# A change to a kernel

A Trainium2 kernel in Tile. Each change is traced through the code before it is run; then its result is given, and at the end why.

## The inputs

From the reference program:

~~~python
D_MODEL = 2048
BATCH = 1
SEQ = 256
DEPTH = 2
MEM_LEN = 256
N_HEADS = 12
MIX_WIDTH = 3 * D_MODEL // 4
HEAD_DIM = MIX_WIDTH // N_HEADS
DIFF_QK_DIM = HEAD_DIM // 2
N_KV_HEADS = 4
GQA_GROUP = N_HEADS // N_KV_HEADS
KV_WIDTH = N_KV_HEADS * HEAD_DIM
WINDOW = 128
BLOCK = 128
N_MEM_HEADS = 4
MEM_WIDTH = D_MODEL - MIX_WIDTH
MEM_HEAD_DIM = MEM_WIDTH // N_MEM_HEADS
D_FF = 4 * D_MODEL
N_BUCKETS = 32
MAX_DISTANCE = 128
RMS_EPS = 1e-6
NEG_INF = -1e30
N_LAYERS_A = (DEPTH + 1) // 2
N_LAYERS_B = DEPTH // 2
IN_A = 3 * MIX_WIDTH + MEM_WIDTH
IN_B = MIX_WIDTH + 2 * KV_WIDTH + MEM_WIDTH
kernel_name = "hybrid_diffattn_swa_sink_memxattn_encoder"
_drawn_inputs = setup_inputs
def setup_inputs(seed: int = 0) -> dict:
    key = jax.random.key(seed)
    ks = jax.random.split(key, 26)
    f32 = jnp.float32
    def w(k, shape, fan_in):
        return jax.random.normal(k, shape, f32) * fan_in ** -0.5
    def gain(k, shape):
        return 1.0 + 0.05 * jax.random.normal(k, shape, f32)
    x = jax.random.normal(ks[0], (BATCH, SEQ, D_MODEL), f32)
    mem = jax.random.normal(ks[1], (BATCH, MEM_LEN, D_MODEL), f32)
    offset = jax.random.randint(ks[2], (BATCH, 1), 0, 1024, dtype=jnp.int32)
    positions = offset + jnp.arange(SEQ, dtype=jnp.int32)[None, :]
    return {
        "x": x,
        "mem": mem,
        "positions": positions,
        "rel_bias": 0.5 * jax.random.normal(ks[3], (N_BUCKETS, N_HEADS), f32),
        "norm_attn": gain(ks[4], (DEPTH, D_MODEL)),
        "norm_mem": gain(ks[5], (DEPTH, D_MODEL)),
        "norm_mlp": gain(ks[6], (DEPTH, D_MODEL)),
        "w_in_a": w(ks[7], (N_LAYERS_A, D_MODEL, IN_A), D_MODEL),
        "a_q_norm": gain(ks[8], (N_LAYERS_A, DIFF_QK_DIM)),
        "a_k_norm": gain(ks[9], (N_LAYERS_A, DIFF_QK_DIM)),
        "a_lambda_q1": 0.1 * jax.random.normal(ks[10], (N_LAYERS_A, DIFF_QK_DIM), f32),
        "a_lambda_k1": 0.1 * jax.random.normal(ks[11], (N_LAYERS_A, DIFF_QK_DIM), f32),
        "a_lambda_q2": 0.1 * jax.random.normal(ks[12], (N_LAYERS_A, DIFF_QK_DIM), f32),
        "a_lambda_k2": 0.1 * jax.random.normal(ks[13], (N_LAYERS_A, DIFF_QK_DIM), f32),
        "a_subln": gain(ks[14], (N_LAYERS_A, HEAD_DIM)),
        "w_in_b": w(ks[15], (N_LAYERS_B, D_MODEL, IN_B), D_MODEL),
        "b_q_norm": gain(ks[16], (N_LAYERS_B, HEAD_DIM)),
        "b_k_norm": gain(ks[17], (N_LAYERS_B, HEAD_DIM)),
        "b_sink": 0.5 * jax.random.normal(ks[18], (N_LAYERS_B, N_HEADS), f32),
        "w_mem_kv": w(ks[19], (DEPTH, D_MODEL, 2 * MEM_WIDTH), D_MODEL),
        "m_q_norm": gain(ks[20], (DEPTH, MEM_HEAD_DIM)),
        "m_k_norm": gain(ks[21], (DEPTH, MEM_HEAD_DIM)),
        "w_out": w(ks[22], (DEPTH, MIX_WIDTH + MEM_WIDTH, D_MODEL), MIX_WIDTH + MEM_WIDTH),
        "w_up": w(ks[23], (DEPTH, D_MODEL, D_FF), D_MODEL),
        "w_down": w(ks[24], (DEPTH, D_FF, D_MODEL), D_FF),
    }
def setup_inputs(seed=0):
    import zlib
    import numpy as np
    out = dict(_drawn_inputs(seed))
    spreads = {}
    factors = {'norm_mem': 8.0,
     'a_lambda_q1': 8.0,
     'b_q_norm': 8.0,
     'b_k_norm': 8.0,
     'b_sink': 8.0,
     'm_q_norm': 8.0,
     'm_k_norm': 8.0,
     'a_lambda_q2': 3.134}
    for name, (base, spread) in spreads.items():
        noise = np.random.default_rng([zlib.crc32(name.encode()), seed]).standard_normal(out[name].shape)
        drawn = base * np.exp(spread * noise) if base else spread * noise
        out[name] = __import__('jax').numpy.asarray(drawn.astype(out[name].dtype))
    for name, factor in factors.items():
        out[name] = (out[name] * factor).astype(out[name].dtype)
    return out
~~~

## The kernel

This version passes the check below.

~~~python
import math
from collections import deque
from contextlib import ExitStack
import numpy as np
import concourse.bacc as bacc
import concourse.bass as bass
import concourse.tile as tile
from concourse import mybir
from concourse._compat import with_exitstack
from concourse.bass_utils import run_bass_kernel_spmd
from concourse.masks import make_identity
F32 = mybir.dt.float32
F32R = mybir.dt.float32r
BF16 = mybir.dt.bfloat16
I32 = mybir.dt.int32
AF = mybir.ActivationFunctionType
ALU = mybir.AluOpType
AX = mybir.AxisListType
P = 128
S = 256
D = 2048
KT = D // P
FF = 4 * D
EPS = 1e-6
NEG = -1e30
LOWEST = -3.0e38
GAP = 3
BW = 14
WAIT = 2
AHEAD = 2
WARM = 16
LAM_INIT = 0.8 - 0.6 * math.exp(-0.3 * 0)
G_ATTN, G_MEM, G_MLP = 0, 2 * KT, 4 * KT
G_AQ, G_AK, G_BQ, G_BK = 96, 97, 98, 99
G_MQ, G_MK, G_SUB = 100, 102, 104
NG = 105
R_SINK = 256
NR = 268
@with_exitstack
def trunk(ctx: ExitStack, tc: tile.TileContext, xin, xtok, memin, pos, rel, gcol, rows,
          w_a, w_b, w_mem, w_out, w_up, w_down, out):
    nc = tc.nc
    cp = ctx.enter_context(tc.tile_pool(name="cp", bufs=1))
    wp = ctx.enter_context(tc.tile_pool(name="wp", bufs=4))
    xp = ctx.enter_context(tc.tile_pool(name="xp", bufs=1))
    tp = ctx.enter_context(tc.tile_pool(name="tp", bufs=1))
    pp = ctx.enter_context(tc.tile_pool(name="pp", bufs=4, space=bass.MemoryType.PSUM))
    dp = ctx.enter_context(tc.tile_pool(name="dp", bufs=1, space=bass.MemoryType.DRAM))
    uid = [0]
    def nm(s):
        uid[0] += 1
        return f"{s}{uid[0]}"
    def bank(tag="aux"):
        return pp.tile([P, 512], F32, tag=tag, name=nm(tag))
    def half(tag):
        return xp.tile([P, 2, 256], F32R, tag=tag, name=nm(tag), bufs=16 if tag == "x2" else 12)
    def blk(shape, dt):
        return xp.tile(shape, dt, tag="blk", name=nm("blk"), bufs=10)
    def big(shape):
        return xp.tile(shape, F32, tag="big", name=nm("big"), bufs=1)
    def t2k(shape, dt=F32):
        return tp.tile(shape, dt, tag="t2k", name=nm("t2k"), bufs=6)
    def t1k():
        return tp.tile([P, 256], F32, tag="t1k", name=nm("t1k"), bufs=4)
    def small(n):
        return tp.tile([P, n], F32, tag="sm", name=nm("sm"), bufs=36)
    def as32(t):
        return t.bitcast(F32)
    gc = cp.tile([P, NG], F32, name="gc")
    nc.scalar.dma_start(gc, gcol)
    xt = cp.tile([P, 2, D], F32, name="xt")
    nc.scalar.preload_act_table_set("natural_log_exp_and_others")
    ident = cp.tile([P, P], F32, name="ident")
    make_identity(nc, ident)
    ones = cp.tile([P, P], F32, name="ones")
    nc.vector.memset(ones, 1.0)
    warm = bank()
    for _ in range(WARM):
        nc.tensor.matmul(warm[:, 0:P], lhsT=ones, rhs=ones, start=True, stop=True)
    acc = cp.tile([P, S], F32, name="acc")
    r2 = cp.tile([P, 2], F32, name="r2")
    ssq = cp.tile([P, 2, 4], F32, name="ssq")
    gs = cp.tile([P, 5], F32, name="gs")
    neglam = cp.tile([P, 1], F32, name="neglam")
    rw = cp.tile([P, NR], F32, name="rw")
    def inv_sqrt(dst, src, n):
        y = small(n)
        nc.scalar.activation(y, src, AF.Ln)
        nc.scalar.activation(y, y, AF.Exp, scale=-0.5)
        e = small(n)
        nc.vector.tensor_tensor(e, y, y, op=ALU.mult)
        nc.vector.scalar_tensor_tensor(e, e, -0.5, src, op0=ALU.mult, op1=ALU.mult)
        nc.vector.scalar_tensor_tensor(dst, e, 1.5, y, op0=ALU.add, op1=ALU.mult)
    tasks = []
    clock = [0]
    class Task:
        def __init__(self, stages, after=(), wait=0, gap=GAP, front=False):
            self.stages = deque(stages)
            self.after = list(after)
            self.gap = gap
            self.ready = clock[0] + wait
            tasks.insert(0 if front else len(tasks), self)
        def can(self):
            return all(not t.stages for t in self.after)
        def step(self):
            self.stages.popleft()()
            self.ready = clock[0] + self.gap
            if not self.stages:
                tasks.remove(self)
    def tick(n=1):
        clock[0] += 1
        for _ in range(n):
            for t in tasks:
                if t.ready <= clock[0] and t.can():
                    t.step()
                    break
    def flush():
        while tasks:
            next(t for t in tasks if t.can()).step()
    weights = {"a": w_a, "b": w_b, "mem0": w_mem[0], "mem1": w_mem[1], "out0": w_out[0], "out1": w_out[1],
               "up0": w_up[0], "up1": w_up[1], "down0": w_down[0], "down1": w_down[1]}
    plan = deque()
    def plan_chunks(name, chunks):
        plan.extend((name, c, j) for c in chunks for j in range(8))
    def plan_down(name):
        plan.extend((name, c, j) for h in range(2) for j in range(32) for c in (2 * h, 2 * h + 1))
    plan.extend(("a", c, j) for j in range(8) for c in (6, 0))
    for layer, (name, chunks) in enumerate((("a", (3, 7, 1, 4, 8, 2, 5, 9)), ("b", (3, 4, 0, 1, 2, 5)))):
        plan_chunks(name, chunks)
        plan_chunks(f"mem{layer}", range(2))
        plan_chunks(f"out{layer}", range(4))
        plan_chunks(f"up{layer}", range(16))
        plan_down(f"down{layer}")
    ready = deque()
    behind = [None]
    def fetch_part(key, raw, hi, lo, s):
        name, c, j = key
        behind[0] = nc.sync.dma_start(raw[:, s], weights[name][c, j][:, s])
        nc.scalar.copy(hi[:, s], raw[:, s])
        nc.vector.tensor_tensor(lo[:, s], raw[:, s], as32(hi)[:, s], op=ALU.subtract)
    def new_piece():
        raw = wp.tile([P, 1024], F32, tag="raw", name=nm("raw"))
        hi = wp.tile([P, 1024], F32R, tag="hi", name=nm("hi"))
        lo = wp.tile([P, 1024], F32R, tag="lo", name=nm("lo"))
        return plan.popleft(), raw, hi, lo
    def fetch(n=1, lead=None):
        new = [new_piece() for _ in range(n)]
        for i in range(2 if lead else 1):
            if lead:
                lead(i)
            for p in new:
                fetch_part(*p, slice(i * 512, i * 512 + 512) if lead else slice(0, 1024))
        ready.extend((p[0], p[2], p[3]) for p in new)
    def piece(name, c, j):
        while plan and len(ready) <= AHEAD:
            fetch()
        key, hi, lo = ready.popleft()
        assert key == (name, c, j), (key, name, c, j)
        return hi, lo
    def split_gain(hi, lo, src, g):
        nc.scalar.activation(hi, src, AF.Copy, scale=g)
        nc.vector.scalar_tensor_tensor(lo, src, g, as32(hi), op0=ALU.mult, op1=ALU.subtract)
    def split(hi, lo, src):
        nc.scalar.copy(hi, src)
        nc.vector.tensor_tensor(lo, src, as32(hi), op=ALU.subtract)
    def make_x2(src, g, tag="x2"):
        t = half(tag)
        split_gain(t[:, 0, :], t[:, 1, :], src, g)
        return t
    def add_sq(k, src):
        if k == 0:
            nc.scalar.activation(acc, src, AF.Square)
        else:
            sq = t1k()
            nc.scalar.activation(sq, src, AF.Square)
            nc.gpsimd.tensor_tensor(acc, acc, sq, op=ALU.add)
    def tok_stats(st):
        ps = bank()
        for t in range(2):
            nc.tensor.matmul(ps[:, t:t + 1], lhsT=acc[:, t * P:(t + 1) * P], rhs=ones[:, 0:1], start=True, stop=True)
        e1 = small(2)
        nc.vector.tensor_scalar(e1, ps[:, 0:2], 1.0 / D, EPS, op0=ALU.mult, op1=ALU.add)
        nc.vector.tensor_scalar_mul(st[:, 0:2], e1, EPS)
        inv_sqrt(st[:, 2:4], e1, 2)
    def chunk_sq(c):
        for t in range(2):
            junk = t2k([P, 512])
            nc.scalar.activation(junk, xt[:, t, c * 512:(c + 1) * 512], AF.Square, accum_out=ssq[:, t, c:c + 1])
    def mean_sq():
        e1 = small(2)
        nc.vector.tensor_reduce(e1, ssq, axis=AX.X, op=ALU.add)
        nc.vector.tensor_scalar(e1, e1, 1.0 / D, EPS, op0=ALU.mult, op1=ALU.add)
        return e1
    def row_stats(st):
        e1 = mean_sq()
        nc.vector.tensor_scalar_mul(st[:, 0:2], e1, EPS)
        inv_sqrt(st[:, 2:4], e1, 2)
    def mlp_stats():
        nc.vector.reciprocal(r2, mean_sq())
    def to_features(c, X2, gain, tag):
        def two(i):
            pt = bank(tag)
            for dd in range(2):
                d = 4 * c + 2 * i + dd
                for t in range(2):
                    nc.tensor.transpose(out=pt[:, dd * S + t * P:dd * S + (t + 1) * P], in_=xt[:, t, d * P:(d + 1) * P], identity=ident)
            for dd in range(2):
                d = 4 * c + 2 * i + dd
                X2[d] = make_x2(pt[:, dd * S:(dd + 1) * S], gc[:, gain + d:gain + d + 1])
        return Task([lambda: two(0), lambda: two(1)], wait=1, gap=1)
    def mms_tok(ps, k, hi, lo, X2):
        ws = slice((k % 2) * 512, (k % 2) * 512 + 512)
        for t in range(2):
            xh = X2[k][:, 0, t * P:(t + 1) * P]
            xl = X2[k][:, 1, t * P:(t + 1) * P]
            nc.tensor.matmul(ps[t], lhsT=xh, rhs=hi[:, ws], start=(k == 0), stop=False)
            nc.tensor.matmul(ps[t], lhsT=xh, rhs=lo[:, ws], start=False, stop=False)
            nc.tensor.matmul(ps[t], lhsT=xl, rhs=hi[:, ws], start=False, stop=(k == KT - 1))
    def chunk_tok(w, c, X2, before=None, steps=1):
        ps = [bank("mm") for _ in range(2)]
        for j in range(8):
            if before is not None:
                before(j)
            hi, lo = piece(w, c, j)
            for kk in range(2):
                mms_tok(ps, 2 * j + kk, hi, lo, X2)
            tick(steps)
        return ps
    def chunk_pair(w, ca, cb, X2, lead, before):
        pa = [bank("mm") for _ in range(2)]
        pb = [bank("aux") for _ in range(2)]
        for j in range(8):
            if j == 0:
                fetch(2, lead)
            else:
                before(j)
            two = [(pa, *piece(w, ca, j)), (pb, *piece(w, cb, j))] if j else [(pa, *ready.popleft()[1:]), (pb, *ready.popleft()[1:])]
            for kk in range(2):
                for ps, hi, lo in two:
                    mms_tok(ps, 2 * j + kk, hi, lo, X2)
            tick()
            tick()
        return pa, pb
    def chunk_out(w, c, nj, x2_of, tag, steps=1):
        ps = [bank(tag) for _ in range(4)]
        def cols(kk, o):
            return slice(kk * 512 + o * P, kk * 512 + (o + 1) * P)
        def hi_mm(o, k, hi, x2):
            nc.tensor.matmul(ps[o], lhsT=hi[:, cols(k % 2, o)], rhs=x2.rearrange("p a s -> p (a s)"),
                             start=(k == 0), stop=(k == 2 * nj - 1))
        def lo_mm(o, k, lo, x2):
            nc.tensor.matmul(ps[o][:, 256:512], lhsT=lo[:, cols(k % 2, o)], rhs=x2[:, 0, :], start=False, stop=False)
        for j in range(0, nj, 2):
            two = [piece(w, c, j + i) for i in range(2)]
            x2 = [x2_of(2 * j + i) for i in range(4)]
            if j == 0:
                for o in range(4):
                    hi_mm(o, 0, two[0][0], x2[0])
            for kk in range(4):
                for o in range(4):
                    lo_mm(o, 2 * j + kk, two[kk // 2][1], x2[kk])
            for kk in range(1 if j == 0 else 0, 4):
                for o in range(4):
                    hi_mm(o, 2 * j + kk, two[kk // 2][0], x2[kk])
            for _ in range(2):
                tick(steps)
        return ps
    def norm_T(ps, st, nseg, g, before=None):
        dim = 512 // nseg
        qn = []
        hi = blk([P, 4, S], F32R)
        lo = blk([P, 4, S], F32R)
        def rows():
            ms = small(2 * nseg)
            rs = small(2 * nseg)
            for t in range(2):
                sq = t2k([P, 512])
                nc.scalar.activation(sq, ps[t], AF.Square)
                m = ms[:, t * nseg:(t + 1) * nseg]
                nc.vector.tensor_reduce(m, sq.rearrange("p (n d) -> p n d", d=dim), axis=AX.X, op=ALU.add)
                nc.vector.tensor_scalar(m, m, 1.0 / dim, st[:, t:t + 1], op0=ALU.mult, op1=ALU.add)
            inv_sqrt(rs, ms, 2 * nseg)
            for t in range(2):
                q = t2k([P, 512])
                nc.vector.tensor_tensor(q.rearrange("p (n d) -> p n d", d=dim), ps[t].rearrange("p (n d) -> p n d", d=dim),
                                        rs[:, t * nseg:(t + 1) * nseg].unsqueeze(2).broadcast_to([P, nseg, dim]), op=ALU.mult)
                qn.append(q)
        def tr():
            for t in range(2):
                pt = bank()
                for h in range(4):
                    nc.tensor.transpose(out=pt[:, h * P:(h + 1) * P], in_=qn[t][:, h * P:(h + 1) * P], identity=ident)
                ts = slice(t * P, (t + 1) * P)
                split_gain(hi[:, :, ts], lo[:, :, ts], pt.rearrange("p (h s) -> p h s", s=P), g)
        if before is None:
            rows()
            return (hi, lo), Task([tr], wait=WAIT)
        def late():
            before()
            rows()
        return (hi, lo), Task([late, tr], wait=2, gap=WAIT)
    def val_f32(v, ps, st):
        for t in range(2):
            nc.scalar.activation(v[:, t, :], ps[t], AF.Copy, scale=st[:, 2 + t:3 + t])
    def val_split(ps, st):
        hi = blk([P, 2, 512], F32R)
        lo = blk([P, 2, 512], F32R)
        for t in range(2):
            split_gain(hi[:, t, :], lo[:, t, :], ps[t], st[:, 2 + t:3 + t])
        return hi, lo
    def transpose_p(p_of):
        pt = bank()
        for kt in range(2):
            for qt in range(2):
                nc.tensor.transpose(out=pt[:, kt * S + qt * P:kt * S + (qt + 1) * P], in_=p_of(qt)[:, kt * P:(kt + 1) * P], identity=ident)
        return pt
    def diff_head(hl, qT, kT, v, bias, H2, hg):
        box = {}
        def scores():
            box["s"] = []
            m = small(4)
            nm_ = small(4)
            sm = small(4)
            ps = [bank(), bank()]
            for qt in range(2):
                qs = slice(qt * P, (qt + 1) * P)
                for a, b in ((0, 0), (0, 1), (1, 0)):
                    for c in range(2):
                        r = slice(c * 64, c * 64 + 64)
                        nc.tensor.matmul(ps[c][:, qt * S:(qt + 1) * S], lhsT=qT[a][r, hl, qs], rhs=kT[b][r, hl, :],
                                         start=(a + b == 0), stop=(a == 1))
            for qt in range(2):
                s = t2k([P, 2, S])
                for c in range(2):
                    i = c * 2 + qt
                    nc.vector.tensor_tensor_reduce(s[:, c, :], ps[c][:, qt * S:(qt + 1) * S], bias[:, hg, qt, :], 1.0, LOWEST,
                                                   ALU.add, ALU.max, m[:, i:i + 1])
                    nc.vector.tensor_scalar_mul(nm_[:, i:i + 1], m[:, i:i + 1], -1.0)
                    nc.scalar.activation(s[:, c, :], s[:, c, :], AF.Exp, bias=nm_[:, i:i + 1], scale=1.0, accum_out=sm[:, i:i + 1])
                box["s"].append(s)
            box["sm"] = sm
        def values():
            sm = box["sm"]
            rec = small(2)
            nc.vector.reciprocal(rec, sm[:, 2:4])
            rho = small(2)
            nc.vector.scalar_tensor_tensor(rho, sm[:, 0:2], neglam[:, 0:1], rec, op0=ALU.mult, op1=ALU.mult)
            for qt in range(2):
                s = box["s"][qt]
                nc.vector.scalar_tensor_tensor(s[:, 0, :], s[:, 1, :], rho[:, qt:qt + 1], s[:, 0, :], op0=ALU.mult, op1=ALU.add)
            pt = transpose_p(lambda qt: box["s"][qt][:, 0, :])
            aT = t2k([P, 512])
            nc.scalar.copy(aT, pt)
            box["aT"] = aT
        def mix():
            sm = box["sm"]
            aT = box["aT"]
            po = bank()
            ss = small(2)
            for qt in range(2):
                o = po[:, qt * P:(qt + 1) * P]
                for kt in range(2):
                    nc.tensor.matmul(o, lhsT=aT[:, kt * S + qt * P:kt * S + (qt + 1) * P], rhs=v[:, kt, hl * P:(hl + 1) * P],
                                     start=(kt == 0), stop=(kt == 1))
                junk = t1k()
                nc.scalar.activation(junk[:, 0:P], o, AF.Square, accum_out=ss[:, qt:qt + 1])
            s2 = small(2)
            nc.vector.scalar_tensor_tensor(s2, sm[:, 0:2], EPS, sm[:, 0:2], op0=ALU.mult, op1=ALU.mult)
            nc.vector.scalar_tensor_tensor(ss, ss, 1.0 / P, s2, op0=ALU.mult, op1=ALU.add)
            rs = small(2)
            inv_sqrt(rs, ss, 2)
            on = t1k()
            nc.vector.tensor_tensor(on.rearrange("p (a e) -> p a e", e=P), po[:, 0:S].rearrange("p (a e) -> p a e", e=P),
                                    rs.unsqueeze(2).broadcast_to([P, 2, P]), op=ALU.mult)
            box["on"] = on
        def finish():
            pt = bank()
            for qt in range(2):
                nc.tensor.transpose(out=pt[:, qt * P:(qt + 1) * P], in_=box["on"][:, qt * P:(qt + 1) * P], identity=ident)
            t = half("h2")
            split_gain(t[:, 0, :], t[:, 1, :], pt[:, 0:S], gs[:, 4:5])
            H2[hg] = t
        return scores, values, mix, finish
    def plain_head(hl, kl, qT, kT, v, bias, sink, H2, hg, tag):
        box = {}
        def scores():
            ps = bank()
            for qt in range(2):
                qs = slice(qt * P, (qt + 1) * P)
                o = ps[:, qt * S:(qt + 1) * S]
                nc.tensor.matmul(o, lhsT=qT[0][:, hl, qs], rhs=kT[0][:, kl, :], start=True, stop=False)
                nc.tensor.matmul(o, lhsT=qT[0][:, hl, qs], rhs=kT[1][:, kl, :], start=False, stop=False)
                nc.tensor.matmul(o, lhsT=qT[1][:, hl, qs], rhs=kT[0][:, kl, :], start=False, stop=True)
            s = t2k([P, 2, S])
            nmx = small(2)
            sm = small(2)
            if bias is not None:
                m = small(2)
                for qt in range(2):
                    nc.vector.tensor_tensor_reduce(s[:, qt, :], ps[:, qt * S:(qt + 1) * S], bias[:, hg, qt, :], 1.0, LOWEST,
                                                   ALU.add, ALU.max, m[:, qt:qt + 1])
                nc.vector.tensor_scalar(nmx, m, sink, -1.0, op0=ALU.max, op1=ALU.mult)
                src = s
            else:
                src = ps.rearrange("p (a k) -> p a k", k=S)
                nc.vector.tensor_reduce(nmx, src, axis=AX.X, op=ALU.max, negate=True)
            for qt in range(2):
                nc.scalar.activation(s[:, qt, :], src[:, qt, :], AF.Exp, bias=nmx[:, qt:qt + 1], scale=1.0, accum_out=sm[:, qt:qt + 1])
            if sink is not None:
                es = small(2)
                nc.scalar.activation(es, nmx, AF.Exp, bias=sink, scale=1.0)
                nc.vector.tensor_tensor(sm, sm, es, op=ALU.add)
            rec = small(2)
            nc.vector.reciprocal(rec, sm)
            for qt in range(2):
                nc.vector.tensor_scalar_mul(s[:, qt, :], s[:, qt, :], rec[:, qt:qt + 1])
            box["s"] = s
        def values():
            pt = transpose_p(lambda qt: box["s"][:, qt, :])
            ah = t2k([P, 512], F32R)
            al = t2k([P, 512], F32R)
            split(ah, al, pt)
            box["a"] = (ah, al)
        def finish():
            ah, al = box["a"]
            po = bank()
            o = po[:, 0:S]
            es = slice(kl * P, (kl + 1) * P)
            for kt in range(2):
                ks = slice(kt * S, (kt + 1) * S)
                nc.tensor.matmul(o, lhsT=v[0][:, kt, es], rhs=ah[:, ks], start=(kt == 0), stop=False)
                nc.tensor.matmul(o, lhsT=v[0][:, kt, es], rhs=al[:, ks], start=False, stop=False)
                nc.tensor.matmul(o, lhsT=v[1][:, kt, es], rhs=ah[:, ks], start=False, stop=(kt == 1))
            t = half(tag)
            split(t[:, 0, :], t[:, 1, :], o)
            H2[hg] = t
        return scores, values, finish
    bkt = dp.tile([4, 64 * S], BF16, name="bkt")
    bsv = dp.tile([P, 12 * 2 * S], F32, name="bsv")
    tabs = {}
    def bias_distance():
        pq = t1k().bitcast(I32)
        nc.sync.dma_start(pq, pos.rearrange("(a s) -> a s", a=1).broadcast_to([P, S]))
        pk = small(2).bitcast(I32)
        nc.sync.dma_start(pk, pos.rearrange("(t p) -> p t", p=P))
        dl = t2k([P, 2, S], I32)
        for t in range(2):
            nc.gpsimd.tensor_tensor(dl[:, t, :], pk[:, t:t + 1].broadcast_to([P, S]), pq, op=ALU.subtract)
        tabs["f"] = t2k([P, 2, S])
        nc.vector.tensor_copy(tabs["f"], dl)
    def bias_size():
        f, n, b = tabs["f"], t2k([P, 2, S]), t2k([P, 2, S])
        nc.vector.scalar_tensor_tensor(n, f, -1.0, f, op0=ALU.mult, op1=ALU.max)
        nc.vector.tensor_scalar_min(b, n, 8.0)
        tabs["n"], tabs["b"] = n, b
    def bias_steps(*at):
        for thr in at:
            nc.vector.scalar_tensor_tensor(tabs["b"], tabs["n"], float(thr), tabs["b"], op0=ALU.is_ge, op1=ALU.add)
    def bias_side():
        f = tabs["f"]
        nc.vector.tensor_scalar(f, f, 0.0, 16.0, op0=ALU.is_gt, op1=ALU.mult)
        bb = t1k().bitcast(BF16).rearrange("p (t k) -> p t k", k=S)
        nc.vector.tensor_tensor(bb, tabs["b"], f, op=ALU.add)
        nc.sync.dma_start(bkt.rearrange("(t g) (r k) -> (g r) t k", t=2, k=S), bb)
    def bias_table():
        tab = cp.tile([P, 48], F32, name="tab")
        nc.vector.memset(tab, 0.0)
        for g in range(4):
            nc.sync.dma_start(tab[32 * g:32 * g + 32, 12 * g:12 * g + 12], rel)
        parts = []
        for i in range(3):
            part = cp.tile([P, 48], BF16, name=f"tab{i}")
            nc.vector.tensor_copy(part, tab)
            if i < 2:
                nc.vector.tensor_tensor(tab, tab, part, op=ALU.subtract)
            parts.append(part)
        it = cp.tile([P, 1], I32, name="iti")
        for g in range(4):
            nc.gpsimd.iota(it[32 * g:32 * g + 32, :], pattern=[[0, 1]], base=0, channel_multiplier=1)
        itf = cp.tile([P, 1], F32, name="itf")
        nc.vector.tensor_copy(itf, it)
        tabs["parts"], tabs["iota"] = parts, itf
    def bias_hot(i):
        oh = blk([P, 8, S], BF16)
        hot = oh.rearrange("p r q -> p (r q)")
        with tc.issue_after(behind[0].ins):
            for g in range(4):
                nc.sync.dma_start(hot[32 * g:32 * g + 32, :], bkt[g:g + 1, i * 2048:(i + 1) * 2048].broadcast_to([32, 2048]))
        nc.vector.tensor_scalar(hot, hot, tabs["iota"][:, 0:1], None, op0=ALU.is_equal)
        tabs[i] = oh
    def bias_rows(i, bias):
        oh = tabs[i]
        for qt in range(2):
            ps = bank()
            for r in range(8):
                for n, part in enumerate(tabs["parts"]):
                    nc.tensor.matmul(ps[:, r * 48:(r + 1) * 48], lhsT=oh[:, r, qt * P:(qt + 1) * P], rhs=part, start=(n == 0), stop=(n == 2))
            (nc.scalar.copy if qt else nc.vector.tensor_copy)(
                bias[:, :, qt, :].rearrange("p h (g r) -> p h g r", r=64)[:, :, :, 8 * i:8 * i + 8],
                ps[:, 0:384].rearrange("p (r g h) -> p h g r", g=4, h=12))
    def bias_save(bias):
        nc.sync.dma_start(bsv, bias.rearrange("p h t k -> p (h t k)"))
    def bias_load():
        bias = big([P, 12, 2, S])
        nc.sync.dma_start(bias.rearrange("p h t k -> p (h t k)"), bsv)
        a = bias[:, :, 0, P:S]
        nc.gpsimd.affine_select(out=a, in_=a, pattern=[[0, 12], [-1, P]], compare_op=ALU.is_ge, fill=NEG, base=0, channel_multiplier=1)
        b = bias[:, :, 1, 0:P]
        nc.gpsimd.affine_select(out=b, in_=b, pattern=[[0, 12], [1, P]], compare_op=ALU.is_ge, fill=NEG, base=0, channel_multiplier=-1)
        return bias
    def scalars():
        nc.sync.dma_start(rw, rows.broadcast_to([P, NR]))
        lv = rw[:, 0:256].rearrange("p (a b d) -> p a b d", a=2, b=2)
        pr = t1k()[:, 0:128].rearrange("p (a d) -> p a d", a=2)
        nc.vector.tensor_tensor(pr, lv[:, :, 0, :], lv[:, :, 1, :], op=ALU.mult)
        lm = small(2)
        nc.vector.tensor_reduce(lm, pr, axis=AX.X, op=ALU.add)
        le = small(2)
        nc.scalar.activation(le, lm, AF.Exp)
        nc.vector.tensor_tensor(neglam, le[:, 1:2], le[:, 0:1], op=ALU.subtract)
        nc.vector.tensor_scalar_add(neglam, neglam, -LAM_INIT)
        nc.vector.tensor_scalar_mul(gs[:, 0:1], gc[:, G_AQ:G_AQ + 1], 64 ** -0.5)
        nc.vector.tensor_scalar_mul(gs[:, 1:2], gc[:, G_BQ:G_BQ + 1], 128 ** -0.5)
        nc.vector.tensor_scalar_mul(gs[:, 2:4], gc[:, G_MQ:G_MQ + 2], 128 ** -0.5)
        nc.vector.tensor_scalar_mul(gs[:, 4:5], gc[:, G_SUB:G_SUB + 1], 1.0 - LAM_INIT)
    mst = cp.tile([P, 4], F32, name="mst")
    def mem_part(layer, qm, qd, H2):
        M2 = [None] * KT
        box = {}
        def before(j):
            if j % 2 == 0:
                raw = wp.tile([P, 4, S], F32, tag="raw", name=nm("raw"))
                nc.sync.dma_start(raw, memin[:, 512 * j:512 * j + 1024].rearrange("p (k s) -> p k s", s=S))
                box["raw"] = raw
            for k in (2 * j, 2 * j + 1):
                src = box["raw"][:, k % 4, :]
                M2[k] = make_x2(src, gc[:, G_MEM + layer * KT + k:G_MEM + layer * KT + k + 1])
            if layer == 0 and j % 2 == 0:
                for k in range(2 * j, 2 * j + 4):
                    add_sq(k, box["raw"][:, k % 4, :])
        ps = chunk_tok(f"mem{layer}", 0, M2, before)
        kT, kd = norm_T(ps, mst, 4, gc[:, G_MK + layer:G_MK + layer + 1],
                        (lambda: tok_stats(mst)) if layer == 0 else None)
        vbox = [None, None]
        heads = [plain_head(h, h, qm, kT, vbox, None, None, H2, 12 + h, "x2") for h in range(4)]
        for h in heads:
            Task(h[:1], (qd, kd))
        ps = chunk_tok(f"mem{layer}", 1, M2)
        flush()
        vbox[0], vbox[1] = val_split(ps, mst)
        for h in heads:
            Task(h[1:])
    def out_proj(layer, H2):
        X2 = [None] * KT
        for c in range(4):
            ps = chunk_tok(f"out{layer}", c, H2, steps=2)
            for t in range(2):
                d = xt[:, t, c * 512:(c + 1) * 512]
                nc.vector.tensor_tensor(d, ps[t], d, op=ALU.add)
            chunk_sq(c)
            to_features(c, X2, G_MLP + layer * KT, "aux")
        return X2
    def mlp(layer, X2, last):
        hT = []
        wide = big([P, 6, 4, S])
        for c in range(16):
            ps = chunk_out(f"up{layer}", c, 8, lambda k: X2[k], "mm" if c % 2 == 0 else "aux", 2 if c == 0 else 1)
            if c == 0:
                mlp_stats()
            ht = wide[:, c] if c < 6 else blk([P, 4, S], F32)
            for o in range(4):
                t = t1k()
                nc.scalar.copy(t, ps[o][:, 256:512])
                nc.vector.tensor_tensor(t, ps[o][:, 0:256], t, op=ALU.add)
                nc.vector.scalar_tensor_tensor(ht[:, o, :], t, 0.0, t, op0=ALU.max, op1=ALU.mult)
            hT.append(ht)
        N2 = [None] * KT
        def h2_of(k):
            t = half("h2")
            split(t[:, 0, :], t[:, 1, :], hT[k // 4][:, k % 4, :])
            return t
        for half_ in range(2):
            tag = "mm" if half_ == 0 else "aux"
            ps = [[bank(tag) for _ in range(2)] for _ in range(2)]
            chunks = (2 * half_, 2 * half_ + 1)
            def mms(n, t, k, hi, lo, x2):
                ws = slice((k % 2) * 512, (k % 2) * 512 + 512)
                xh = x2[:, 0, t * P:(t + 1) * P]
                xl = x2[:, 1, t * P:(t + 1) * P]
                nc.tensor.matmul(ps[n][t], lhsT=xh, rhs=hi[:, ws], start=(k == 0), stop=False)
                nc.tensor.matmul(ps[n][t], lhsT=xh, rhs=lo[:, ws], start=False, stop=False)
                nc.tensor.matmul(ps[n][t], lhsT=xl, rhs=hi[:, ws], start=False, stop=(k == 4 * KT - 1))
            def finish(n, t):
                c = chunks[n]
                d = xt[:, t, c * 512:(c + 1) * 512]
                nc.vector.scalar_tensor_tensor(d, ps[n][t], r2[:, t:t + 1], d, op0=ALU.mult, op1=ALU.add)
                if last:
                    nc.sync.dma_start(out[:, t * D + c * 512:t * D + (c + 1) * 512], d)
            held = []
            for j in range(32):
                w2 = [piece(f"down{layer}", c, j) for c in chunks]
                x2 = [h2_of(2 * j), h2_of(2 * j + 1)]
                if last and half_ == 1 and j >= 30:
                    held.append((j, w2, x2))
                    continue
                for kk in range(2):
                    for t in range(2):
                        for n in range(2):
                            mms(n, t, 2 * j + kk, *w2[n], x2[kk])
                tick()
                tick()
            for n in range(2):
                for t in range(2):
                    for j, w2, x2 in held:
                        for kk in range(2):
                            mms(n, t, 2 * j + kk, *w2[n], x2[kk])
                    finish(n, t)
                if not last:
                    chunk_sq(chunks[n])
                    to_features(chunks[n], N2, G_ATTN + KT, tag)
        return N2
    X2 = [None] * KT
    st0 = cp.tile([P, 4], F32, name="st0")
    xs = {}
    def load_x(j):
        if j < 8:
            xs[j] = xp.tile([P, 2, S], F32, tag="h2", name=nm("xs"), bufs=12)
            nc.sync.dma_start(xs[j], xin[:, 2 * S * j:2 * S * j + 2 * S].rearrange("p (k s) -> p k s", s=S))
    def load_residual(i):
        c, t = i // 2, i % 2
        with tc.issue_after(behind[0].ins):
            nc.sync.dma_start(xt[:, t, c * 512:(c + 1) * 512], xtok[:, t * D + c * 512:t * D + (c + 1) * 512])
    def take_x(k):
        X2[k] = make_x2(xs[k // 2][:, k % 2, :], gc[:, G_ATTN + k:G_ATTN + k + 1])
    def first_x(k):
        if k == 0:
            xs[0] = xp.tile([P, 2, S], F32, tag="h2", name=nm("xs"), bufs=12)
        nc.sync.dma_start(xs[0][:, k, :], xin[:, S * k:S * k + S])
        take_x(k)
    def next_x(j):
        if j == 1:
            load_x(1)
        load_x(j + 1)
        take_x(2 * j)
        take_x(2 * j + 1)
        if j > 1:
            load_residual(j - 2)
    bias = big([P, 12, 2, S])
    Task([scalars], wait=4)
    prep = Task([bias_distance, bias_size, lambda: bias_steps(12, 16), lambda: bias_steps(23, 32), lambda: bias_steps(46, 64, 91),
                 bias_side, bias_table], wait=5, gap=1)
    rows_done = [Task([lambda i=i: bias_hot(i), lambda i=i: bias_rows(i, bias)], [prep], wait=BW + 2 * i) for i in range(8)]
    Task([lambda: bias_save(bias)], rows_done)
    H2 = [None] * KT
    heads_of = lambda g, qd, kd, qT, kT, v: [Task(diff_head(h, qT, kT, v, bias, H2, 4 * g + h), [qd, kd] + rows_done) for h in range(4)]
    pv, pq = chunk_pair("a", 6, 0, X2, first_x, next_x)
    v = blk([P, 2, 512], F32)
    def start_stats(v=v):
        row_stats(st0)
        val_f32(v, pv, st0)
    stats = Task([lambda: (load_residual(6), load_residual(7))] + [lambda c=c: chunk_sq(c) for c in range(4)] + [start_stats],
                 gap=1, front=True)
    qT, qd = norm_T(pq, st0, 8, gs[:, 0:1], lambda: None)
    qd.after.append(stats)
    for g in range(3):
        if g:
            ps = chunk_tok("a", 6 + g, X2)
            v = blk([P, 2, 512], F32)
            val_f32(v, ps, st0)
            ps = chunk_tok("a", g, X2)
            qT, qd = norm_T(ps, st0, 8, gs[:, 0:1])
        ps = chunk_tok("a", 3 + g, X2, steps=1 if g else 2)
        kT, kd = norm_T(ps, st0, 8, gc[:, G_AK:G_AK + 1])
        heads_of(g, qd, kd, qT, kT, v)
    ps = chunk_tok("a", 9, X2)
    qm, qd = norm_T(ps, st0, 4, gs[:, 2:3])
    mem_part(0, qm, qd, H2)
    X2 = out_proj(0, H2)
    X2 = mlp(0, X2, False)
    st1 = cp.tile([P, 4], F32, name="st1")
    H2 = [None] * KT
    bias = bias_load()
    ps = chunk_tok("b", 3, X2, steps=2)
    row_stats(st1)
    kT, kd = norm_T(ps, st1, 4, gc[:, G_BK:G_BK + 1])
    ps = chunk_tok("b", 4, X2)
    vv = val_split(ps, st1)
    for g in range(3):
        ps = chunk_tok("b", g, X2)
        qT, qd = norm_T(ps, st1, 4, gs[:, 1:2])
        for h in range(4):
            n = 4 * g + h
            Task(plain_head(h, n // 3, qT, kT, vv, bias, rw[:, R_SINK + n:R_SINK + n + 1], H2, n, "h2"), [qd, kd])
    ps = chunk_tok("b", 5, X2)
    qm, qd = norm_T(ps, st1, 4, gs[:, 3:4])
    mem_part(1, qm, qd, H2)
    X2 = out_proj(1, H2)
    mlp(1, X2, True)
    flush()
def _pieces(w):
    n, k, m = w.shape
    return np.ascontiguousarray(
        w.reshape(n, k // 256, 2, P, m // 512, 512).transpose(0, 4, 1, 3, 2, 5)).reshape(n, m // 512, k // 256, P, 1024)
def _cols(v):
    n, d = v.shape
    return v.reshape(n * (d // P), P).T
def _token_major(x):
    return np.ascontiguousarray(x.reshape(2, P, D).transpose(1, 0, 2)).reshape(P, 2 * D)
def _feature_major(x):
    return np.ascontiguousarray(x.reshape(S, KT, P).transpose(2, 1, 0)).reshape(P, KT * S)
def kernel(**inputs):
    a = {k: np.asarray(v) for k, v in inputs.items()}
    two = lambda v: np.concatenate([v, v], axis=1).T
    gcol = np.concatenate(
        [_cols(a["norm_attn"]), _cols(a["norm_mem"]), _cols(a["norm_mlp"]), two(a["a_q_norm"]), two(a["a_k_norm"]),
         a["b_q_norm"].T, a["b_k_norm"].T, a["m_q_norm"].T, a["m_k_norm"].T, a["a_subln"].T], axis=1)
    rows = np.concatenate([a["a_lambda_q1"], a["a_lambda_k1"], a["a_lambda_q2"], a["a_lambda_k2"], a["b_sink"]], axis=1)
    arrays = {
        "xin": _feature_major(a["x"][0]),
        "xtok": _token_major(a["x"][0]),
        "memin": _feature_major(a["mem"][0]),
        "pos": a["positions"].reshape(S),
        "rel": a["rel_bias"],
        "gcol": gcol,
        "rows": rows,
        "w_a": _pieces(a["w_in_a"])[0],
        "w_b": _pieces(a["w_in_b"])[0],
        "w_mem": _pieces(a["w_mem_kv"]),
        "w_out": _pieces(a["w_out"]),
        "w_up": _pieces(a["w_up"]),
        "w_down": _pieces(a["w_down"]),
    }
    nc = bacc.Bacc("TRN2", target_bir_lowering=False, num_devices=1)
    feed, args = {}, []
    for name, v in arrays.items():
        v = np.ascontiguousarray(v)
        feed[f"in_{name}"] = v
        args.append(nc.dram_tensor(f"in_{name}", v.shape, mybir.dt.from_np(v.dtype), kind="ExternalInput").ap())
    out = nc.dram_tensor("out", (P, 2 * D), F32, kind="ExternalOutput").ap()
    with tile.TileContext(nc) as tc:
        trunk(tc, *args, out)
    r = run_bass_kernel_spmd(nc, [feed], core_ids=[0])
    y = np.asarray(r.results[0]["out"]).reshape(P, 2, D)
    return np.ascontiguousarray(y.transpose(1, 0, 2)).reshape(1, S, D)
~~~

## The check

Each version is built for the chip and then run in the instruction-level simulator with its race detector on. The run must end, and the outputs must be finite and agree with the reference within bounds. A version can fail by a data race, a semaphore race, a deadlock, NaN or inf, wrong values, a read of memory that it has not written, or a refusal by the build. The simulator fills memory that was never written with NaN and refuses most reads of bytes that still belong to an earlier tile. Tile gives a tile its slot at its first write; tiles of one tag take their slots in the order in which the code first writes them, while other ready work may be reordered; a deadlock over slots is found when the kernel is built. The race detector takes semaphore waits and drains, with what follows from them, as order. Queue order serves between TensorE's matmuls and transposes, except in the row-tile case below; on another engine it does not order a compute instruction's write after an earlier compute instruction's read, whatever the distance. It also counts as data races, when nothing orders them, two engines on one PSUM bank and 32-partition quadrant, reads included; two matmuls from different row tiles of one tiling mode into one bank and quadrant; and two Pool instructions in which different Q7 cores both read or both write the same 16 partitions, the cores being counted from each operand's start partition. A wait on an engine's compute instruction covers its earlier compute instructions. Most reads of SBUF or PSUM bytes last written under another tensor's name are refused, padding included.

## Change 1, to the kernel above

~~~diff
--- before.py
+++ after.py
@@ -25,7 +25,7 @@
 NEG = -1e30
 LOWEST = -3.0e38
 GAP = 3
-BW = 14
+BW = 16
 WAIT = 2
 AHEAD = 2
 WARM = 16
~~~

### Trace

1. The diff has one hunk: `BW = 14` becomes `BW = 16`. `BW` appears only in `rows_done = [Task([... bias_hot(i) ..., ... bias_rows(i, bias)], [prep], wait=BW + 2 * i) ...]`. Those eight tasks become ready at clock 16, 18, ..., 30 instead of 14, ..., 28. The tags touched through order are `blk` (10), `aux` (4 banks), `t2k` (6), `t1k` (4) and `big` (1). No shape, index or operand changes.

2. Early ticks. `scalars` runs at 4 and `prep` at 5 to 11, so `bkt`, `tabs["parts"]` and `tabs["iota"]` exist before any `bias_hot`. `chunk_pair` ends at clock 16, where hot0 now runs (before: hot0 at 14, hot1 at 16). `behind[0]` was set by the first fetch, so `behind[0].ins` is valid.

3. Chunk ("a",3), `steps=2`, clocks 17 to 24: `stats` takes one stage per tick from 17 to 22. Beside it: 18 hot1, 19 rows0, 20 hot2, 21 rows1, 22 hot3, 23 rows2 then `late`, 24 hot4. Do the `aux` banks run out while `pq` holds two? `bias_rows` asks for `ps = bank()` twice and each bank is emptied by its copy in that step, so two held plus two equals four. `late` stays at 23, as with 14, and `pv` is still read at 22.

4. Clocks 25 to 32, chunk ("a",7): rows3, hot5, rows4, hot6, rows5, hot7, rows6, then the q transpose at 32. Then 33 rows7, 34 `bias_save`, 35 the k transpose, 36 to 38 scores of heads 0 to 2, 39 and 40 values of heads 0 and 1. Could a head read `bias` too soon? Each head has `[qd, kd] + rows_done`, and `can` demands empty stages, so scores come after rows7.

5. `blk`, in first-write order: hot0, hot1, hot2, v, hot3 to hot7, q hi, q lo, v1, k hi, k lo. At most three hots overlap. At 35 the live tiles are v, q pair, v1, k pair: six. At 49 and 50 the second q and k pairs are written; head 3's scores ran at 48, so the first pairs have no reader left, and v, v1 and four tiles remain. `v2` comes after 56, with head 3's `mix` at 54. Ten slots suffice.

6. `t2k` is tighter. Scores at 36, 37, 38 make six live `s` tiles; q and k normals were freed at 32 and 35. `aT` of head 0 is written after the transposes that last read its two `s` tiles. At the end of clock 40: aT0, aT1, two `s` of head 2, then `norm_T` adds two `sq`: six. Its `q` tiles take the slots of `sq`, which `tensor_reduce` has consumed, so six stay.

7. Next chunk: 41 values of head 2, 42 to 44 mixes, 45 to 47 finishes, 48 scores of head 3. The q transpose, ready at 42, waits behind them until 49 (47 with the old value). At the end of 48 the live tiles are two q normals and two `s`; the k norm adds two `sq`, then two `q`: six again. Is one short? `sq` is dead before `q` is written, and clock 49 frees the q normals without needing a new `t2k` slot. Closed.

8. Later groups: at the end of 64 aT, two `s` and two normals make five; scores at 75 to 77 make six after the k transpose at 74; at the end of 80 three `aT` and two normals make five.

9. `t1k`: mixes at 42, 43, 44 leave two `on` tiles plus transient junk before the third: four or fewer. `mem0` runs mixes at 81 to 83 and finishes at 84 to 86; `add_sq` before 83 meets two `on` tiles, and its own tile is consumed at once by the Pool add.

10. Head 11 finishes at 96, the last tick of mem chunk 1. `flush()` empties the list at the same clock under either value, so `out_proj` and everything later starts from the same task list. `bias_save` ran at 34, well before `bias = bias_load()` rebinds the name its lambda reads; `wide` takes the `big` slot after all head scores.

11. `bias_save` waits on the sync queue for rows7, whose matmuls need only weights fetched earlier on that queue, so no cycle arises there. Tile derives the semaphores from the accesses, and no access is new.

12. Weighing: the change is a two-tick delay with no new operand. The riskiest place is the full `t2k` at the end of 48, closed by `tensor_reduce(m, sq...)` ending `sq` before `q` is written. A pass is forecast.

Verdict before the run: it passes the check (chance of passing: 95 in 100).

### Result

The version passed the check. It also gave the right result on a Trainium2 chip.

## Why change 1 passed

A near version deadlocked:

~~~text
DeadlockException: Deadlock detected!
Tile t2k259_1659 (needed by I-1660, InstActivation from kernel.py::278) is waiting for a slot of tag 't2k' of pool 'tp' (bufs=6); all of that tag's slots are held by t2k233_1543, t2k234_1550, t2k243_1592, t2k244_1599, t2k253_1641, t2k254_1648.
Tile mm344_1967 (needed by I-1975, InstMatmult from kernel.py::216) is waiting for a slot of tag 'mm' of pool 'pp' (bufs=4); all of that tag's slots are held by mm200_1283, mm201_1284, mm265_1678, mm266_1679.
[cut]
~~~

From that version to this one:

~~~diff
--- before.py
+++ after.py
@@ -26,5 +26,5 @@
 LOWEST = -3.0e38
 GAP = 3
-BW = 18
+BW = 16
 WAIT = 2
 AHEAD = 2
~~~

`BW` sets when `bias_rows` lets heads start, so it sets how many values steps precede the third `norm_T` call, the second for q, at the end of clock 40; three scores precede it under 16 and 18 alike. With 16, `rows_done` finishes at 33, scores run at 36, 37, 38 and values of heads 0 and 1 at 39 and 40. Then `aT`, written by `nc.scalar.copy(aT, pt)`, has replaced each pair of `s` tiles: two `aT` and head 2's two `s` hold four of six `t2k` slots, and the two `sq` fit.

With 18, the last `bias_rows` falls at 35, the k transpose at 37, and scores at 38, 39, 40. No values step precedes `norm_T`. The message shows this: the waiting tile is followed in numbering by chunk banks, and the six holders are three pairs, evidently three heads' `s` tiles. `sq` is first written before any values work.

Why values cannot free them is likely the `sm` tag: its `rec` and `rho` are first written after `norm_T`'s `ms`, which needs `sq`; the cut message does not show that link. The `mm` line is a consequence: the banks `norm_T` must read stay held. The deciding rule, first writes of one tag in code order, comes from the check's statement; the slot counts come from code and message.

The trace in hindsight. Step 6 decided it: its count at the end of 40, "aT0, aT1, two `s` of head 2, then `norm_T` adds two `sq`: six", recounts correctly, on the clocks of step 4. Step 12 places the greatest risk at "the full `t2k` at the end of 48"; the near version shows the narrower point is clock 40, where two ticks more leave three `s` pairs and no `aT`. The count at 48 itself is right: two normals, two `s`, two `sq`. Recounted clocks in steps 2 to 10 hold, including 47 for the old q transpose. Two steps are inexact without harm to the forecast. Step 1's list of tags leaves out `sm` and `h2`, which the head tasks also use, and `sm` is the likely link named above. Step 11 says the matmuls of rows7 need only weights; they read `oh` and `tabs["parts"]`, whose data also came earlier on the sync queue, so its conclusion stands. The result settles the `t2k`, `blk` and `aux` slot doubts.

To carry over. When a change delays tasks that share a slot tag with inline code, replay the clock to each inline allocation and count live tiles there, checking that the steps which free them are written before it, through other tags they use as well.
